# A change to a kernel

A Trainium2 kernel in raw Bass. Each change is traced through the code before it is run; then its result is given, and at the end why.

## The inputs

From the reference program:

~~~python
D_MODEL = 1024
BATCH = 1
SEQ = 512
DEPTH = 1
GDN_HEADS = 8
GDN_HEAD_DIM = 128
GDN_WIDTH = GDN_HEADS * GDN_HEAD_DIM
SSD_HEADS = 16
SSD_HEAD_DIM = 64
SSD_WIDTH = SSD_HEADS * SSD_HEAD_DIM
SSD_GROUPS = 2
SSD_STATE = 128
BC_WIDTH = SSD_GROUPS * SSD_STATE
MIX_WIDTH = GDN_WIDTH + SSD_WIDTH
CONV_K = 7
CHUNK = 64
N_EXPERTS = 16
EXPERT_FF = 512
EC_FACTOR = 2
EPS = 1e-6
DT_MIN = 1e-3
DT_MAX = 0.1
CONV_CH = 3 * GDN_WIDTH + SSD_WIDTH + 2 * BC_WIDTH
GATE_CH = GDN_WIDTH + SSD_WIDTH
SCALAR_CH = 4 * GDN_HEADS + 2 * SSD_HEADS
PROJ_OUT = CONV_CH + GATE_CH + SCALAR_CH
F32 = jnp.float32
DEPTH_2 = 2
N_META = 16
HEAD_DIM = 64
N_Q_HEADS = 8
N_KV_HEADS = 2
GROUP = N_Q_HEADS // N_KV_HEADS
ATTN_WIDTH = N_Q_HEADS * HEAD_DIM
KV_WIDTH = N_KV_HEADS * HEAD_DIM
WINDOW = 128
BLOCK = 128
CONV_CH_2 = D_MODEL // 2
CONV_WIDTH = 31
N_BUCKETS = 32
MAX_DISTANCE = 128
D_FF = 2816
N_EXPERTS_2 = 8
TOP_K = 2
D_EXPERT = 1408
N_DENSE = (DEPTH_2 + 1) // 2
N_MOE = DEPTH_2 // 2
def setup_inputs(seed=0):
    out = dict(first_inputs(seed))
    for name, value in second_inputs(seed + 1).items():
        if name != "x":
            out[name + "_2"] = value
    return out
def setup_inputs(seed=0):
    import zlib
    import numpy as np
    out = dict(_drawn_inputs(seed))
    spreads = {}
    factors = {'conv_b': 3.436,
     'gdn_norm_w': 4.659,
     'ssd_D': 6.439,
     'ssd_norm_w': 3.305,
     'norm2_w': 3.162,
     'conv_b_2': 7.308,
     'conv_ln_g_2': 8.0,
     'conv_ln_b_2': 8.0,
     'sinks_2': 21.462,
     'rel_bias_2': 3.278}
    for name, (base, spread) in spreads.items():
        noise = np.random.default_rng([zlib.crc32(name.encode()), seed]).standard_normal(out[name].shape)
        drawn = base * np.exp(spread * noise) if base else spread * noise
        out[name] = __import__('jax').numpy.asarray(drawn.astype(out[name].dtype))
    for name, factor in factors.items():
        out[name] = (out[name] * factor).astype(out[name].dtype)
    return out
~~~

## The kernel

This version passes the check below. Parts that the changes do not touch are left out, as marked.

~~~python
from contextlib import ExitStack
import numpy as np
import concourse.bass as bass
from concourse import mybir
F32 = mybir.dt.float32
ACT = mybir.ActivationFunctionType
ALU = mybir.AluOpType
AX = mybir.AxisListType
P = 128
BANK = 512
SEQ, D = 512, 1024
TILES = SEQ // P
DK = D // P
# ... lines 14 to 33 left out
def level_constants():
# ... lines 35 to 38 left out
    for lev in range(5):
        b = r >> lev
        low = (b[:, None] % 2 == 1) & (b[None, :] == b[:, None] - 1)
# ... lines 42 to 44 left out
class Core:
# ... lines 46 to 48 left out
    def sem(self, name):
        self.n += 1
        self.sems.append(self.sem_ctx.enter_context(self.nc.semaphore(f"{name}_{self.n}")))
        return self.sems[-1]
# ... lines 53 to 72 left out
    def __init__(self, eng, sem, base=0):
        self.eng, self.sem, self.base, self.n = eng, sem, base, 0
# ... lines 75 to 96 left out
        def rows(t):
            return slice(t * P, (t + 1) * P)
# ... lines 99 to 168 left out
def project_first(core, A, weights, prefetched):
# ... lines 170 to 177 left out
    with ExitStack() as ctx:
        sb = lambda name, *shape: core.sb(ctx, name, [P, *shape])
        w, w_landed = weights.buf, weights.landed
        scal_w, rows = prefetched.scal_w, prefetched.scal_rows
        taps = sb("taps", CCH, TAPS + 1)
        padded = sb("padded", 2, SEQ + 2 * PAD)
        mixed = sb("mixed", 2, SEQ)
# ... lines 185 to 194 left out
        sums = core.ps(ctx, "sums", [P, BANK])
# ... lines 196 to 207 left out
        with core.block() as block:
# ... lines 209 to 224 left out
            def _(pe):
# ... lines 226 to 240 left out
                def turn(n):
                    m = n - V0
                    pe.wait_ge(activated, n + 1)
                    if m >= 2:
                        pe.wait_ge(moved, m - 1)
                    elif m == 0:
                        pe.wait_ge(line_out, 1)
                    for t in range(TILES):
                        last = pe.transpose(turned[:, m % 2, tl(t)], core.chan[:, n, tl(t)], ident)
                    last.then_inc(transposed, 1)
# ... lines 251 to 418 left out
class GateWeights:
    RING = 3
    KH = DK // 2
# ... lines 422 to 427 left out
        self.core = core
# ... lines 429 to 435 left out
        g, half = divmod(piece, 2)
# ... lines 437 to 457 left out
def gated_delta(core, A, gate_weights):
    FIRST, INNER = 4, 6
    Q = P // 4
    W = 2 * TILES * Q
    with ExitStack() as ctx:
# ... lines 463 to 470 left out
        small = core.hid[:, TILES, :].rearrange("p (n d c) -> p n d c", d=2, c=P)
        st, rest, uu = (small[:, n, :, :] for n in range(3))
        pxy = core.ps(ctx, "pxy", [P, 2, W])
        px, py = pxy[:, 0, :], pxy[:, 1, :]
# ... lines 475 to 484 left out
        low = shapes[:, 0:(FIRST + 1) * 2 * Q].rearrange("p (l d c) -> p l d c", l=FIRST + 1, d=2)
# ... lines 486 to 975 left out
def ssd_and_output(core, A, gate_weights, route):
# ... lines 977 to 982 left out
    with ExitStack() as ctx:
        sb = lambda name, *shape: core.sb(ctx, name, [P, *shape])
        KH = DK // 2
# ... lines 986 to 1022 left out
        transposed, out_made, out_read, moved_a, moved_v, y_scaled, blanked, cleared = (
# ... lines 1024 to 1065 left out
        with core.block() as block:
# ... lines 1067 to 1139 left out
            def _(pe):
# ... lines 1141 to 1201 left out
                def turn(k):
                    if k == 0:
                        pe.wait_ge(o_gated, TILES)
                        pe.wait_ge(exped, QUARTERS)
                    if k == DK // 2:
                        pe.wait_ge(o_gated, GATES)
                    if k == DK:
                        pe.wait_ge(y_scaled, TILES * SG)
                    if k >= 2:
                        pe.wait_ge(moved_a if k % 2 == 0 else moved_v, k // 2)
                    src = core.o_acc if k < DK else core.y_acc
                    for t in range(TILES):
                        last = pe.transpose(turned[:, k % 2, tl(t)], src[:, t, k % DK * P:(k % DK + 1) * P], ident)
                    last.then_inc(transposed, 1)
# ... lines 1216 to 1508 left out
        self.rows = core.sb(ctx, "slot_rows", [P, 2, D])
# ... lines 1510 to 1513 left out
def expert_choice_route(core, route, choice, weights):
    with ExitStack() as ctx:
# ... lines 1516 to 1533 left out
        Q = P // TILES
# ... lines 1535 to 1632 left out
        py, po = (core.ps(ctx, s, [P, 2, BANK]) for s in ("py", "po"))
# ... lines 1634 to 1751 left out
                def add(j):
                    for half in range(2):
                        for t in range(TILES):
                            n = (2 * j + half) * TILES + t
                            dve.wait_ge(o_made, n + 1)
                            h = core.hid[:, t, half * BANK:(half + 1) * BANK]
                            dve.tensor_tensor(h, h, po[:, n % 2, :], ALU.add).then_inc(o_read, 1)
# ... lines 1759 to 1770 left out
        core.feat = core.sb(ctx, "feat", [P, DK, SEQ])
        core.wr = core.sb(ctx, "wr", [P, DK, NE])
# ... lines 1773 to 1805 left out
META, NTOK = 16, SEQ + 16
HALF = NTOK // 2
LAYERS = 2
QH, KVH, HD, CC, CW = 8, 2, 64, 512, 31
CCK = CC // P
BUCKETS, MAX_DIST, WINDOW = 32, 128, 128
MASKED = -1.0e30
ALPHA = (2 * LAYERS) ** 0.25
LN_EPS = 1e-5
DFF, NX, DX = 2816, 8, 1408
FC, XC = DFF // P, DX // P
# ... lines 1817 to 1821 left out
def row_cols(t):
    return slice(META + t * P, META + (t + 1) * P) if t < TILES else slice(0, META)
# ... lines 1824 to 1840 left out
        self.core, self.A, self.scratch = core, A, A["scratch"]
        self.columns_in, self.tables_in = core.sem("columns_in"), core.sem("tables_in")
    def load(self, sp):
        core = self.core
# ... lines 1845 to 1852 left out
class TokenNorm:
    def __init__(self, core, ctx, A, which, rows, feat):
        sb = lambda name, *shape: core.sb(ctx, name, [P, *shape])
        self.core, self.rows, self.feat = core, rows, feat
        self.src = A["norm_rows"][which:which + 1, :]
        self.gb, self.stats, self.mv, self.rt = sb("gb", 2, D), sb("stats", len(rows), 2, 6), sb("mv", len(rows), 2), sb("rt", len(rows), 2)
# ... lines 1859 to 1863 left out
    def take_stats(self, dve, n, half):
        t, r = self.rows[n]
        dve.bn_stats(self.stats[0:r, n, half, :], self.core.hid[0:r, t, half * BANK:(half + 1) * BANK]).then_inc(self.measured, 1)
    def center(self, dve, n, mean_square=None, taken=None):
        t, r = self.rows[n]
        h, mv, rt = self.core.hid[0:r, t, :], self.mv[0:r, n, :], self.rt[0:r, n, :]
        dve.wait_ge(self.measured, taken or 2 * n + 2)
        dve.bn_aggr(mv, self.stats[0:r, n, :, :].rearrange("p a s -> p (a s)")).then_inc(self.joined, 1)
        dve.wait_ge(self.joined, n + 1)
        if mean_square is None:
            dve.tensor_scalar(rt[:, 0:1], mv[:, 1:2], LN_EPS, None, ALU.add).then_inc(self.spread_made, 1)
        else:
            dve.scalar_tensor_tensor(out=rt[:, 0:1], in0=mean_square, scalar=LN_EPS, in1=mv[:, 1:2],
                                     op0=ALU.mult, op1=ALU.add).then_inc(self.spread_made, 1)
        dve.wait_ge(self.gains_in, 16)
        dve.scalar_tensor_tensor(out=h, in0=h, scalar=mv[:, 0:1], in1=self.gb[0:r, 0, :],
                                 op0=ALU.subtract, op1=ALU.mult).then_inc(self.scaled, 1)
# ... lines 1881 to 1885 left out
    def finish(self, dve, n):
        t, r = self.rows[n]
        h, rt = self.core.hid[0:r, t, :], self.rt[0:r, n, :]
        self.invert(dve, n)
        dve.wait_ge(self.inverse, n + 1)
        dve.wait_ge(self.scaled, n + 1)
        dve.scalar_tensor_tensor(out=h, in0=h, scalar=rt[:, 1:2], in1=self.gb[0:r, 1, :],
                                 op0=ALU.mult, op1=ALU.add).then_inc(self.normed, 1)
    def normalize(self, dve, n, mean_square=None, taken=None):
        self.center(dve, n, mean_square, taken)
        self.finish(dve, n)
# ... lines 1897 to 1900 left out
    def turn(self, pe, n, banks):
        t, r = self.rows[n]
        pe.wait_ge(self.normed, n + 1)
        if n:
            pe.wait_ge(self.moved, n)
        for k in range(DK):
            last = pe.transpose(banks[k // 4][:, (k % 4) * r:(k % 4 + 1) * r], self.core.hid[0:r, t, k * P:(k + 1) * P],
                                self.core.cst[0:r, ID0:ID0 + r])
        last.then_inc(self.transposed, 1)
# ... lines 1910 to 1916 left out
def enter_second_block(core, A, loads):
    with ExitStack() as ctx:
        rows = [(TILES, META)] + ROWS[:TILES]
        norm = TokenNorm(core, ctx, A, 0, rows, core.feat)
# ... lines 1921 to 1924 left out
        banks = [turned[:, 0, :], turned[:, 1, :]]
        meta_in, gain_in, squared, meaned, entered = (core.sem(x) for x in "meta_in gain_in squared meaned entered".split())
        centred, deviated, rooted, inverse, scaled = (core.sem(x) for x in "centred deviated rooted inverse scaled".split())
        with core.block() as block:
            @block.sync
            def _(sp):
                sp.dma_start(g[:, :], A["final_norm"].to_broadcast([P, D])).then_inc(gain_in, 16)
                sp.dma_start(core.hid[0:META, TILES, :], A["meta"]).then_inc(meta_in, 16)
# ... lines 1933 to 1935 left out
            def _(act):
                for t in range(TILES):
                    if t >= 2:
                        act.wait_ge(squared, t - 1)
                    act.activation(sq[:, t % 2, :], core.hid[:, t, :], ACT.Square, accum_out=stat[:, 0, t:t + 1]).then_inc(squared, 1)
# ... lines 1941 to 1959 left out
            def _(dve):
# ... lines 1961 to 1968 left out
                def finish(t):
                    h = core.hid[:, t, :]
                    dve.wait_ge(norm.gains_in, 16)
                    dve.wait_ge(deviated, t + 1)
                    dve.scalar_tensor_tensor(out=h, in0=h, scalar=stat[:, 3, t:t + 1], in1=norm.gb[:, 0, :],
                                             op0=ALU.add, op1=ALU.mult).then_inc(scaled, 1)
                    dve.wait_ge(rooted, t + 1)
                    dve.reciprocal(stat[:, 5, t:t + 1], stat[:, 5, t:t + 1]).then_inc(inverse, 1)
                    dve.wait_ge(inverse, t + 1)
                    dve.wait_ge(scaled, t + 1)
                    dve.scalar_tensor_tensor(out=h, in0=h, scalar=stat[:, 5, t:t + 1], in1=norm.gb[:, 1, :],
                                             op0=ALU.mult, op1=ALU.add).then_inc(norm.normed, 1)
# ... lines 1981 to 1990 left out
class ProjectionWeights:
    def __init__(self, core, ctx, A, i, lead_in=None):
        self.src = A["w_in_2"][i]
        self.buf = (core.lead, core.sb(ctx, "w", [P, 4, DK * P]))
        self.landed = (lead_in or core.sem("w_landed"), core.sem("w_landed"))
# ... lines 1996 to 2006 left out
def project_and_attend(core, A, i, weights, mix_in):
# ... lines 2008 to 2023 left out
    with ExitStack() as ctx:
# ... lines 2025 to 2038 left out
        (projected, taken, v_made, v_out, gated, own, padded, s_made, s_read, soft_own, maxed, exped, inv, scaled, t_made,
         t_out, o_made, o_out, centred, squared, rooted, inverse, normed, silu) = (core.sem(x) for x in (
# ... lines 2041 to 2066 left out
        with core.block() as block:
# ... lines 2068 to 2095 left out
            def _(pe):
                def chunk_half(n, g, c, half, part=None):
                    if n >= RINGS and not part:
                        pe.wait_ge(taken, n - RINGS + 1)
# ... lines 2100 to 2110 left out
                def column_sums(n0, src):
                    for half in range(2):
                        n = n0 + half
                        pe.wait_ge(taken, n - RINGS + 1)
# ... lines 2115 to 2131 left out
                def turn(u, m):
                    hk, nq, q0, keys = units[u]
                    at, nk = sum(k[1] for k in keys[:m]), keys[m][1]
                    if moves[0]:
                        pe.wait_ge(t_out, moves[0])
                    for j in range(G):
                        last = pe.transpose(ptr[0:nk, j * nq:(j + 1) * nq], s[0:nq, u % 2, slot(j), at:at + nk], ident[0:nq, 0:nq])
                    last.then_inc(t_made, 1)
                    moves[0] += 1
# ... lines 2141 to 2190 left out
            def _(act):
                def take(n, dst, f, half):
                    act.wait_ge(projected, n + 1)
                    act.activation(dst[:, cols(half)], ring[:, n % RINGS, 0:HALF], f).then_inc(taken, 1)
# ... lines 2195 to 2220 left out
                act.activation(core.v_tok[0:META, 4, :], ps[0:META, 1, 0:P], ACT.Copy).then_inc(v_out, 1)
# ... lines 2222 to 2224 left out
                act.wait_ge(taken, SUMS)
                act.sem_inc(taken, 1)
                for c in range(CCK):
                    act.wait_ge(centred, CCK + c + 1)
                    if c == CCK - 1:
                        act.wait_ge(taken, SUMS + 1)
                        act.sem_inc(taken, 1)
                    act.activation(sq[:, c, :], core.conv[:, c, :], ACT.Square).then_inc(squared, 1)
                for h in range(EARLY, EARLY + 2):
                    gate(h)
                for half in range(2):
                    n = SQUARES + half
                    act.wait_ge(projected, n + 1)
                    act.activation(rt[:, cols(half)], ring[:, n % RINGS, 0:HALF], ACT.Sqrt, scale=1.0 / CC, bias=eps).then_inc(taken, 1)
                act.wait_ge(taken, SQUARES + 2)
# ... lines 2240 to 2242 left out
                for u, (hk, nq, q0, keys) in enumerate(units):
                    last_part = 2 * upto(u)
                    for m, (k0, nk, _) in enumerate(keys):
# ... lines 2246 to 2260 left out
                    act.activation(core.attn[:, hk * 2:hk * 2 + 2, q0:q0 + nq],
                                   po[:, 0:2 * nq].rearrange("p (c q) -> p c q", c=2), ACT.Copy).then_inc(o_out, 1)
                    if u == len(units) - 4:
                        for c in range(CCK):
                            act.wait_ge(normed, c + 1)
                            act.activation(core.conv[:, c, :], core.conv[:, c, :], ACT.Silu, scale=param(c, 0), bias=param(c, 1)
                                           ).then_inc(silu, 1)
            @block.vector
            def _(dve):
                for c in range(CCK):
                    dve.wait_ge(taken, 2 * (4 + c) + 2)
# ... lines 2272 to 2276 left out
                with dve.Fori(0, CCK // 2) as r:
                    done = r * (2 * CW)
                    for j in range(CW):
                        for e in range(2):
                            c = r * 2 + e
                            src = glu[:, bass.ds(c, 1), :].rearrange("p a n -> p (a n)")
                            out = core.conv[:, bass.ds(c, 1), :].rearrange("p a n -> p (a n)")
# ... lines 2284 to 2290 left out
                for half in range(2):
                    n = SUMS + half
                    dve.wait_ge(projected, n + 1)
                    for c in range(CCK):
                        x = core.conv[:, c, cols(half)]
# ... lines 2296 to 2300 left out
                for u, (hk, nq, q0, keys) in enumerate(units):
# ... lines 2302 to 2304 left out
                    bias_meta = core.bias_m if nq == META else core.bias_n if len(keys) > 2 else core.bias_0
# ... lines 2306 to 2308 left out
                    last = dve.scalar_tensor_tensor(out=pairs(s[0:nq, u % 2, :, 0:META]), in0=meta(u), scalar=scale,
                                                    in1=pairs(bias_meta[0:nq, heads, 0:META]), op0=ALU.mult, op1=ALU.add)
                    if width > META:
                        last = dve.scalar_tensor_tensor(out=pairs(s[0:nq, u % 2, :, META:width]),
                                                        in0=main(u)[:, :, :, 2 * P + META - width:], scalar=scale,
                                                        in1=pairs(core.bias_n[0:nq, heads, 2 * META + 2 * P - width:]),
                                                        op0=ALU.mult, op1=ALU.add)
                    last.then_inc(s_read, 1)
                    dve.wait_ge(s_read, u + 1)
                    sink = core.sinks[0:nq, i * QH + hk * G:i * QH + (hk + 1) * G]
                    steps.mark(dve.tensor_reduce(x[:, 0, :], s[0:nq, u % 2, :, 0:width], AX.X, ALU.max))
                    steps.wait()
                    steps.mark(dve.tensor_tensor(x[:, 0, :], x[:, 0, :], sink, ALU.max))
                    steps.wait()
                    dve.tensor_tensor(x[:, 1, :], sink, x[:, 0, :], ALU.subtract)
                    dve.tensor_scalar(x[:, 2, :], x[:, 0, :], -1.0, None, ALU.mult).then_inc(maxed, 1)
                    dve.wait_ge(exped, u + 1)
                    steps.mark(dve.tensor_tensor(x[:, 4, :], x[:, 3, :], x[:, 1, :], ALU.add))
                    steps.wait()
                    dve.reciprocal(x[:, 5, :], x[:, 4, :]).then_inc(inv, 1)
                    if u == 0:
                        dve.wait_ge(rooted, 1)
                        dve.reciprocal(rt, rt).then_inc(inverse, 1)
                        dve.wait_ge(inverse, 1)
                        for c in range(CCK):
                            dve.tensor_tensor(core.conv[:, c, :], core.conv[:, c, :], rt, ALU.mult).then_inc(normed, 1)
def mix_layer(core, A, i, mix_in, loads=None):
    with ExitStack() as ctx:
        sb = lambda name, *shape: core.sb(ctx, name, [P, *shape])
        early = core.vg[:, 0:DK // 2 * 2 * CCK * P].rearrange("p (m a c x) -> p m a c x", m=DK // 2, a=2, c=CCK)
        late = sb("late", DK // 2, 2, CCK, P)
        wo = sb("wo", DK, D)
# ... lines 2341 to 2349 stand in the diff
        def cols(half):
# ... lines 2351 to 2360 stand in the diff
                sp.dma_start(late[:, :, :, :, :].rearrange("p m a c x -> p m (a c x)"),
                             A["w_mix_2"][i, DK // 2:].rearrange("m p x -> p m x")).then_inc(late_in, 16)
                sp.dma_start(wo[:, :, :], A["w_out_2"][i].rearrange("(k p) n -> p k n", p=P)).then_inc(wo_in, 16)
                norm.load(sp)
                if loads:
                    loads(sp)
            @block.tensor
            def _(pe):
                pe.wait_ge(mix_in, 16)
                for m in range(DK):
                    if m >= 2:
                        pe.wait_ge(gated_c, m - 1)
                    if m == DK // 2:
                        pe.wait_ge(late_in, 16)
                    wp = (early, late)[m // (DK // 2)]
                    for a, src in enumerate((core.attn, core.conv)):
                        for half in range(2):
                            for c in range(CCK):
# ... lines 2379 to 2400 stand in the diff
                for m in range(DK):
                    for g in (m, DK + m):
                        act.activation(core.gates[:, g, live], core.gates[:, g, live], ACT.Sigmoid).then_inc(opened, 1)
                for n in range(len(norm.rows)):
                    norm.root(act, n)
                    if n:
                        norm.move(act, n - 1, banks)
                norm.move(act, len(norm.rows) - 1, banks)
            @block.vector
            def _(dve):
                for m in range(DK):
                    dve.wait_ge(made, m + 1)
                    dve.wait_ge(opened, 2 * m + 2)
                    dve.tensor_tensor(halves(core.gates[:, m, live]), pp[:, m % 2, 0, :, 0:H], halves(core.gates[:, m, live]),
# ... lines 2415 to 2442 stand in the diff
    for g in range(4):
        if g:
            dve.wait_ge(summed, turn * 3 + g)
        dve.scalar_tensor_tensor(out=h, in0=h, scalar=1.0 if g else ALPHA, in1=parts[quarter(g), :],
                                 op0=ALU.mult, op1=ALU.add).then_inc(summed if g < 3 else out, 1)
def load_dense(core, A, sp, landed):
    for b in range(2):
        sp.dma_start(core.lead[:, 2 * b:2 * b + 2, :].rearrange("p a x -> p (a x)"),
                     A["ffn_up_2"][b:b + 1].rearrange("c p x -> p (c x)")).then_inc(landed[0], 16)
def dense_ffn(core, A, w_in, weights):
    KH = DK // 2
    PAIRS2 = FC // 2
    (G_P1, U_P1, G_P2, U_P2, G_P6, U_P6, G_P5, U_P5, G_P7, U_P7, G_P3, U_P3, G_P4, U_P4) = range(14)
    PRODUCTS = 14
    GATE, UP = 0, 1
    (C1_G, C1_U, C2_G, C2_U, C5_G, C5_U) = range(6)
    COPIES = 6
    (S11_G, S11_U, S22_G, S22_U, S12_G, S12_U) = range(6)
    SUMS = 6
    (O11, O22, O12, O21) = range(4)
    OPENED = 4
    (H22, H1, H21) = range(3)
    HIDDEN = 3
    with ExitStack() as ctx:
        sb = lambda name, *shape: core.sb(ctx, name, [P, *shape])
        hm = sb("hm", FC, NTOK)
        wd0 = sb("wd0", FC, BANK)
        norm = TokenNorm(core, ctx, A, 2, [(TILES, META)] + ROWS[:TILES], core.feat)
        kept = norm.gb[:, :, :].rearrange("p a d -> p (a d)")
        wd_in = [core.sem("wd_in") for _ in range(2)]
        down, out, summed, small_made, small_out = (core.sem(x) for x in "down out summed small_made small_out".split())
        wdv = A["ffn_down_2"].rearrange("(f p) n -> p f n", p=P)
        def low(ap):
            return ap[:, 0:KH, 0:HALF]
        x11, x12 = core.feat[:, 0:KH, 0:HALF], core.feat[:, 0:KH, HALF:]
        x21, x22 = core.feat[:, KH:, 0:HALF], core.feat[:, KH:, HALF:]
# ... lines 2479 to 2483 left out
        with ExitStack() as up:
            w_second = core.sb(up, "w_second", [P, 4, DK * P])
            sums_w = core.sb(up, "sums_w", [P, 3, 2, KH * P])
            sums_x = core.sb(up, "sums_x", [P, 3, KH, HALF])
            pp = core.ps(up, "pp", [P, 8, BANK])
            product, copied, added, opened, hidden, w_summed, x_summed = (
                core.sem(x) for x in "product copied added opened hidden w_summed x_summed".split())
            w = [buf[:, :, :].rearrange("p (m a) x -> p m a x", m=2) for buf in (core.lead, w_second)]
            t1, t2, t4 = (sums_x[:, n, :, :] for n in range(3))
            t3 = x12
            def weight(r, m, j):
                return w[r % 2][:, m, :, j * KH * P:(j + 1) * KH * P]
            def s1(r):
                return sums_w[:, 0, :, :]
            def s2(r):
                return sums_w[:, 1, :, :]
            def s3(r):
                return weight(r, 1, 0)
            def s4(r):
                return sums_w[:, 2, :, :]
            def bank_x(r, a):
                return pp[:, 2 * a + r % 2, 0:HALF]
            def bank_y(a):
                return pp[:, 4 + a, 0:HALF]
            def bank_z(a):
                return pp[:, 6 + a, 0:HALF]
            with core.block() as block:
                @block.sync
                def _(sp):
# ... lines 2513 to 2517 left out
                    for r in range(2, PAIRS2):
                        sp.wait_ge(product, PRODUCTS * (r - 1))
# ... lines 2520 to 2524 left out
                def _(pe):
                    def multiply(bank, lhs, rhs, a, begin):
                        for k in range(KH):
                            last = pe.matmul(bank, lhs[:, a, k * P:(k + 1) * P], rhs[:, k, :], start=begin and k == 0,
                                             stop=k == KH - 1, skip_group_check=True)
                        last.then_inc(product, 1)
                    for r in range(PAIRS2):
                        pe.wait_ge(w_in[r % 2], 16 * (r // 2 + 1) + (16 if r % 2 == 0 else 0))
                        if r >= 2:
                            pe.wait_ge(opened, OPENED * (r - 2) + O21 + 1)
                            pe.wait_ge(hidden, HIDDEN * (r - 2) + H21 + 1)
                        for a in (GATE, UP):
                            multiply(bank_x(r, a), weight(r, 0, 0), x11, a, True)
                        if r:
                            pe.wait_ge(added, SUMS * (r - 1) + S11_U + 1)
                        for a in (GATE, UP):
                            multiply(bank_y(a), weight(r, 0, 1), x21, a, True)
                        pe.wait_ge(w_summed, 4 * r + 2)
# ... lines 2543 to 2546 left out
                        for a, c in ((GATE, S12_G), (UP, S12_U)):
                            if r:
                                pe.wait_ge(added, SUMS * (r - 1) + c + 1)
                            multiply(bank_z(a), s1(r), t1, a, True)
                        pe.wait_ge(w_summed, 4 * r + 4)
# ... lines 2552 to 2559 left out
                        for a, c in ((GATE, S22_G), (UP, S22_U)):
                            pe.wait_ge(added, SUMS * r + c + 1)
                            multiply(bank_x(r, a), weight(r, 1, 1), t4, a, False)
                @block.scalar
                def _(act):
                    def copy(r, j, dst, bank):
                        act.wait_ge(product, PRODUCTS * r + j + 1)
                        act.activation(dst, bank, ACT.Copy).then_inc(copied, 1)
                    for r in range(PAIRS2):
# ... lines 2569 to 2572 left out
                        act.wait_ge(added, SUMS * r + S11_G + 1)
                        act.activation(c1[GATE], c1[GATE], ACT.Silu).then_inc(opened, 1)
# ... lines 2575 to 2578 left out
                        act.wait_ge(added, SUMS * r + S22_G + 1)
                        act.activation(c5[GATE], c5[GATE], ACT.Silu).then_inc(opened, 1)
                        act.wait_ge(added, SUMS * r + S12_G + 1)
                        act.activation(c2[GATE], c2[GATE], ACT.Silu).then_inc(opened, 1)
                        act.wait_ge(product, PRODUCTS * r + G_P4 + 1)
                        if r:
                            act.wait_ge(hidden, HIDDEN * (r - 1) + H21 + 1)
                        act.activation(open21, bank_x(r, GATE), ACT.Silu).then_inc(opened, 1)
                @block.vector
                def _(dve):
                    def sum_weights(r, steps):
                        for n in steps:
                            if n == 0:
                                dve.wait_ge(w_in[r % 2], 16 * (r // 2 + 1) + (16 if r % 2 == 0 else 0))
                                if r:
                                    dve.wait_ge(product, PRODUCTS * (r - 1) + U_P3 + 1)
                                dve.tensor_tensor(s1(r), weight(r, 1, 0), weight(r, 1, 1), ALU.add).then_inc(w_summed, 1)
                            else:
                                dve.wait_ge(w_summed, 4 * r + n)
                                out, x, y = {1: (s2(r), s1(r), weight(r, 0, 0)), 2: (s4(r), weight(r, 0, 1), s2(r)),
                                             3: (s3(r), weight(r, 0, 0), weight(r, 1, 0))}[n]
                                dve.tensor_tensor(out, x, y, ALU.subtract).then_inc(w_summed, 1)
                    def sum_inputs():
                        for n, (out, x, y) in enumerate(((t1, x12, x11), (t2, x22, t1), (t3, x22, x12), (t4, x21, t2))):
                            if n:
                                dve.wait_ge(x_summed, n)
                            dve.tensor_tensor(out, x, y, ALU.subtract).then_inc(x_summed, 1)
                    def add(r, j, c, dst, bank):
                        dve.wait_ge(product, PRODUCTS * r + j + 1)
                        dve.wait_ge(copied, COPIES * r + c + 1)
                        dve.tensor_tensor(dst, dst, bank, ALU.add).then_inc(added, 1)
                    def open_and(r, o, s):
                        dve.wait_ge(opened, OPENED * r + o + 1)
                        dve.wait_ge(added, SUMS * r + s + 1)
# ... lines 2613 to 2615 left out
                    for r in range(PAIRS2):
# ... lines 2617 to 2628 left out
                        dve.wait_ge(opened, OPENED * r + O21 + 1)
                        dve.wait_ge(product, PRODUCTS * r + U_P4 + 1)
                        dve.tensor_tensor(hm[:, 2 * r + 1, 0:HALF], open21, bank_x(r, UP), ALU.mult).then_inc(hidden, 1)
# ... lines 2632 to 2638 left out
        banks = [turned[:, a, :] for a in range(2)]
        with core.block() as block:
# ... lines 2641 to 2646 left out
            def _(pe):
                for half in range(2):
# ... lines 2649 to 2652 left out
                    last.then_inc(small_made, 1)
# ... lines 2654 to 2670 left out
            def _(dve):
                for half in range(2):
                    dve.wait_ge(small_made, half + 1)
                    add_quarters(dve, core.hid[0:META, TILES, half * BANK:(half + 1) * BANK], pm[:, half, :], summed, half, small_out)
                    dve.wait_ge(small_out, half + 1)
# ... lines 2676 to 2704 left out
class ExpertUnits:
    def __init__(self, core, ctx, A, tables):
# ... lines 2707 to 2709 left out
        self.landed = [core.sem("part_landed") for _ in range(PARTS)]
        self.scattered = core.sem("scattered")
        self.router, self.row, self.route_in = tables.router, tables.row, tables.landed
        self.rows, self.rows_in = core.sb(ctx, "rows", [P, BANK]), core.sem("rows_in")
        self.share = core.sb(ctx, "share", [P, TILES, UT])
        self.first = core.sb(ctx, "first", [P, TILES, UT])
        self.xg = core.sb(ctx, "xg", [P, DK, UT])
        self.shared, self.first_found, self.first_turned = core.sem("shared"), core.sem("first_found"), core.sem("first_turned")
# ... lines 2718 to 2735 left out
def route_top_two(core, A, place, weight, units, weights):
    with ExitStack() as ctx:
# ... lines 2738 to 2756 left out
        made, lt_out, own, exped, counted, ranked = (core.sem(x) for x in "made lt_out own exped counted ranked".split())
        logits = pl[:, 0:P].rearrange("p (t q) -> p t q", t=TILES)[:, :, 0:NX]
        sums = pc[:, 0:(TILES + 1) * NX].rearrange("p (t e) -> p t e", e=NX)
        before, count = sums[:, 0:TILES, :], sums[:, TILES, :]
        ones, ident = core.cst[:, ONE0:ONE0 + P], core.cst[:, ID0:ID0 + P]
        Q = P // TILES
        px = core.ps(ctx, "px", [P, BANK])
        SELECTED = 4 + 2 * TILES + 1 + 2 + 1
        with core.block() as block:
# ... lines 2766 to 2769 left out
            def _(pe):
# ... lines 2771 to 2775 left out
                last.then_inc(made, 1)
                pe.wait_ge(lt_out, TILES)
                pe.transpose(pl[:, 0:P], lt[:, :], ident).then_inc(made, 1)
# ... lines 2779 to 2797 left out
            def _(dve):
# ... lines 2799 to 2806 left out
                dve.wait_ge(made, 1)
                for t in range(TILES):
                    dve.tensor_copy(lt[Q * t:Q * t + NX, :], pr[Q * t:Q * t + NX, 0:P]).then_inc(lt_out, 1)
                dve.wait_ge(made, 2)
# ... lines 2811 to 2819 left out
                dve.tensor_tensor(wt[:, 0, :], top[:, :, 1], top[:, :, 0], ALU.subtract).then_inc(ranked, 1)
# ... lines 2821 to 2836 left out
                dve.tensor_tensor(weights.first[:, :, :], weights.first[:, :, :], hit[:, :, :], ALU.add).then_inc(weights.first_found, 1)
# ... lines 2838 to 2856 left out
            def _(pool):
                for a in range(2):
                    pool.wait_ge(counted, 2 + a)
                    for t in range(TILES):
                        pool.indirect_dma_start(out=A["moe_rows"], out_offset=bass.IndirectOffsetOnAxis(ap=place[:, t, a:a + 1], axis=0),
                                                in_=core.hid[:, t, :], in_offset=None).then_inc(weights.scattered, 16)
def expert_ffn(core, A, place, weight, units, weights, result):
    with ExitStack() as ctx:
        sb = lambda name, *shape: core.sb(ctx, name, [P, *shape])
        gu, down = weights.gu, weights.down
        rows, rows_in, load_rows = weights.rows, weights.rows_in, weights.load_rows
# ... lines 2868 to 2873 left out
        norm = TokenNorm(core, ctx, A, 4, ROWS[:TILES], None)
# ... lines 2875 to 2882 left out
        px, py = (core.ps(ctx, x, [P, BANK]) for x in ("px", "py"))
# ... lines 2884 to 2896 left out
        with core.block() as block:
# ... lines 2898 to 2962 left out
            def _(pe):
# ... lines 2964 to 3026 left out
                for t in range(TILES):
                    if t >= 2:
                        pe.wait_ge(combined, 2 * TILES + t - 1)
                    for h in range(2):
                        added = pe.matmul(pgu[:, t % 2 * 2 + h, :], share_t[half(h), t * P:(t + 1) * P], y[half(h), :], start=True, stop=True)
                    added.then_inc(last_added, 1)
            @block.vector
            def _(dve):
# ... lines 3035 to 3042 left out
                def unit(s, final=False):
                    def multiply(q):
                        n, c0 = QCOLS[q], q * QCOLS[0]
                        dve.wait_ge(silu, s * 2 + q + 1)
                        dve.wait_ge(part_done[2 * q + 1], s + 1)
                        dve.tensor_tensor(hm[:, c0:c0 + n], sg[:, q, 0:n], pgu[:, 2 * q + 1, 0:n], ALU.mult).then_inc(multiplied, 1)
# ... lines 3049 to 3088 left out
                def finish(t):
                    h = core.hid[:, t, :]
                    dve.wait_ge(norm.gains_in, 16)
                    dve.wait_ge(squared, t + 1)
                    dve.scalar_tensor_tensor(out=h, in0=h, scalar=moment[:, 1, t:t + 1], in1=norm.gb[:, 0, :],
                                             op0=ALU.add, op1=ALU.mult).then_inc(scaled, 1)
                    dve.wait_ge(rooted, t + 1)
                    dve.reciprocal(moment[:, 3, t:t + 1], moment[:, 3, t:t + 1]).then_inc(inverse, 1)
                    dve.wait_ge(inverse, t + 1)
                    dve.wait_ge(scaled, t + 1)
                    dve.scalar_tensor_tensor(out=h, in0=h, scalar=moment[:, 3, t:t + 1], in1=norm.gb[:, 1, :],
                                             op0=ALU.mult, op1=ALU.add).then_inc(norm.normed, 1)
# ... lines 3101 to 3109 left out
        core.feat = sb("feat", DK, NTOK)
        core.cols2 = sb("cols2", LAYERS * C2L + 1)
        core.sinks = sb("sinks", LAYERS * QH)
# ... lines 3113 to 3156 left out
        core = Core(nc, ctx)
        core.cst = core.sb(ctx, "cst", [P, NCONST])
        core.cols = core.sb(ctx, "cols", [P, NCOL1])
        core.hid = core.sb(ctx, "hid", [P, TILES + 1, D])
# ... lines 3161 to 3168 left out
def lay_out(inputs):
    a = {k: np.asarray(v) for k, v in inputs.items()}
    one = np.ones((P, 1), np.float32)
    conv = np.concatenate([a["conv_w"][0], a["conv_b"]], axis=0)
# ... lines 3173 to 3241 left out
~~~

## The check

Each version is built for the chip and then run in the instruction-level simulator with its race detector on. The run must end, and the outputs must be finite and agree with the reference within bounds. A version can fail by a data race, a semaphore race, a deadlock, NaN or inf, wrong values, a read of memory that it has not written, or a refusal by the build. The simulator fills memory that was never written with NaN and refuses most reads of bytes that still belong to an earlier tile. The race detector takes semaphore waits and drains, with what follows from them, as order. Queue order serves between TensorE's matmuls and transposes, except in the row-tile case below; on another engine it does not order a compute instruction's write after an earlier compute instruction's read, whatever the distance. It also counts as data races, when nothing orders them, two engines on one PSUM bank and 32-partition quadrant, reads included; two matmuls from different row tiles of one tiling mode into one bank and quadrant; and two Pool instructions in which different Q7 cores both read or both write the same 16 partitions, the cores being counted from each operand's start partition. A wait on an engine's compute instruction covers its earlier compute instructions. Most reads of SBUF or PSUM bytes last written under another tensor's name are refused, padding included.

## Change 1, to the kernel above

~~~diff
--- before.py
+++ after.py
@@ -2341,9 +2341,9 @@
         mixed = core.feat
         norm = TokenNorm(core, ctx, A, 1 + 2 * i, ([] if i else [(TILES, META)]) + ROWS[:TILES], core.feat)
         pp = core.ps(ctx, "pp", [P, 2, 2, 2, BANK])
-        (late_in, wo_in, opened, made, gated_a, gated_c, added, out_made, out_read, small_made, small_sum, small_out) = (
-            core.sem(x) for x in ("late_in wo_in opened made gated_a gated_c added out_made out_read small_made small_sum "
-                                  "small_out").split())
+        (late_in, wo_in, opened, made, gated_a, gated_c, added, out_made, out_read, small_made, small_sum, small_out, in_summed,
+         w_summed) = (core.sem(x) for x in ("late_in wo_in opened made gated_a gated_c added out_made out_read small_made "
+                                            "small_sum small_out in_summed w_summed").split())
         base = META if i else 0
         H = (NTOK - base) // 2
         live = slice(base, NTOK)
@@ -2351,10 +2351,35 @@
             return slice(base + half * H, base + (half + 1) * H)
         def halves(ap):
             return ap.rearrange("p (a n) -> p a n", a=2)
-        outs = [(t, half) for t in range(TILES) for half in range(2)]
+        KH = DK // 2
+        (P1, P2, P6, P5, P7, P3, P4) = range(7)
+        PRODUCTS = 7
+        PAIRS2 = TILES // 2
         small = [] if i else range(2)
         first = 0 if i else 1
         banks = [pp[:, a, 1, 1, :] for a in range(2)]
+        low = [pp[:, 1, a, 0, :] for a in range(2)]
+        w11, w12, w21, w22 = (wo[:, k * KH:(k + 1) * KH, n * BANK:(n + 1) * BANK] for k in range(2) for n in range(2))
+        t1, t2 = (core.vg[:, n * KH * BANK:(n + 1) * KH * BANK].rearrange("p (k n) -> p k n", k=KH) for n in range(2))
+        t3 = w12
+        t4 = core.attn[:, :, 0:BANK]
+        sums = (core.conv[:, :, 0:3 * P], late[:, :, 0, 0:3, :].rearrange("p m c x -> p m (c x)"))
+        def block_of(r, a, k):
+            return mixed[:, k * KH:(k + 1) * KH, row_cols(2 * r + a)]
+        def s1(r):
+            return sums[r][:, :, 0:P]
+        def s2(r):
+            return sums[r][:, :, P:2 * P]
+        def s3(r):
+            return block_of(r, 1, 0)
+        def s4(r):
+            return sums[r][:, :, 2 * P:3 * P]
+        def bank_x(r):
+            return pp[:, r, 0, 0, :]
+        def bank_y(r):
+            return pp[:, r, 1, 0, :]
+        def bank_z(r):
+            return pp[:, r, 0, 1, :]
         with core.block() as block:
             @block.sync
             def _(sp):
@@ -2379,22 +2404,51 @@
                                 last = pe.matmul(pp[:, m % 2, a, half, 0:H], wp[:, m % (DK // 2), a, c, :],
                                                  src[:, c, cols(half)], start=c == 0, stop=c == CCK - 1)
                     last.then_inc(made, 1)
+                def multiply(bank, lhs, rhs, begin):
+                    for k in range(KH):
+                        last = pe.matmul(bank, lhs[:, k, :], rhs[:, k, :], start=begin and k == 0, stop=k == KH - 1,
+                                         skip_group_check=True)
+                    last.then_inc(out_made, 1)
                 pe.wait_ge(wo_in, 16)
-                pe.wait_ge(added, DK)
-                for half in small:
-                    for k in range(DK):
-                        last = pe.matmul(pp[quarter(k % 4), half, 0, 1, :], mixed[:, k, row_cols(TILES)],
-                                         wo[:, k, half * BANK:(half + 1) * BANK], start=k < 4, stop=k >= DK - 4)
-                    last.then_inc(small_made, 1)
-                for n, (t, half) in enumerate(outs):
-                    if n >= 4:
-                        pe.wait_ge(out_read, n - 3)
-                    for k in range(DK):
-                        last = pe.matmul(pp[:, n % 2, n // 2 % 2, 0, :], mixed[:, k, row_cols(t)],
-                                         wo[:, k, half * BANK:(half + 1) * BANK], start=k == 0, stop=k == DK - 1)
-                    last.then_inc(out_made, 1)
-                    if half and first + t:
-                        norm.turn(pe, first + t - 1, banks)
+                pe.wait_ge(gated_c, DK - 1)
+                pe.wait_ge(added, KH)
+                for r in range(PAIRS2):
+                    n = first + 2 * r
+                    if r:
+                        pe.wait_ge(gated_c, DK)
+                        if small:
+                            pe.wait_ge(small_out, 2)
+                    multiply(bank_x(r), block_of(r, 0, 0), w11, True)
+                    if r == 0:
+                        pe.wait_ge(added, DK)
+                    multiply(bank_y(r), block_of(r, 0, 1), w21, True)
+                    if r == 0:
+                        for half in small:
+                            for k in range(DK):
+                                last = pe.matmul(low[half][quarter(k % 4), :], mixed[:, k, row_cols(TILES)],
+                                                 wo[:, k, half * BANK:(half + 1) * BANK], start=k < 4, stop=k >= DK - 4)
+                            last.then_inc(small_made, 1)
+                    pe.wait_ge(in_summed, 4 * r + 2)
+                    pe.wait_ge(w_summed, 2)
+                    pe.wait_ge(out_read, PRODUCTS * r + P1 + 1)
+                    multiply(bank_x(r), s2(r), t2, False)
+                    if r:
+                        norm.turn(pe, n - 2, banks)
+                    multiply(bank_z(r), s1(r), t1, True)
+                    if r:
+                        norm.turn(pe, n - 1, banks)
+                    pe.wait_ge(in_summed, 4 * r + 4)
+                    pe.wait_ge(w_summed, 3)
+                    pe.wait_ge(out_read, PRODUCTS * r + P6 + 1)
+                    multiply(bank_x(r), s3(r), t3, False)
+                    pe.wait_ge(out_read, PRODUCTS * r + P5 + 1)
+                    multiply(bank_z(r), s4(r), w22, False)
+                    if r == 0 and small:
+                        norm.turn(pe, 0, banks)
+                    pe.wait_ge(w_summed, 4)
+                    pe.wait_ge(out_read, PRODUCTS * r + P7 + 1)
+                    multiply(bank_x(r), block_of(r, 1, 1), t4, False)
+                norm.turn(pe, first + TILES - 2, banks)
                 norm.turn(pe, first + TILES - 1, banks)
             @block.scalar
             def _(act):
@@ -2415,28 +2469,77 @@
                                       ALU.mult).then_inc(gated_a, 1)
                     dve.tensor_tensor(halves(core.gates[:, DK + m, live]), pp[:, m % 2, 1, :, 0:H], halves(core.gates[:, DK + m, live]),
                                       ALU.mult).then_inc(gated_c, 1)
-                for half in small:
-                    dve.wait_ge(small_made, half + 1)
-                    add_quarters(dve, core.hid[0:META, TILES, half * BANK:(half + 1) * BANK], pp[:, half, 0, 1, :],
-                                 small_sum, half, small_out)
-                    dve.wait_ge(small_out, half + 1)
-                    norm.take_stats(dve, 0, half)
-                if small:
-                    norm.normalize(dve, 0)
-                for n, (t, half) in enumerate(outs):
-                    dve.wait_ge(out_made, n + 1)
-                    h = core.hid[:, t, half * BANK:(half + 1) * BANK]
-                    dve.scalar_tensor_tensor(out=h, in0=h, scalar=ALPHA, in1=pp[:, n % 2, n // 2 % 2, 0, :],
-                                             op0=ALU.mult, op1=ALU.add).then_inc(out_read, 1)
-                    dve.wait_ge(out_read, n + 1)
-                    norm.take_stats(dve, first + t, half)
-                    if half:
-                        norm.normalize(dve, first + t)
+                def rows(r, a, half):
+                    return core.hid[:, 2 * r + a, half * BANK:(half + 1) * BANK]
+                def begin(r, j, h, bank):
+                    dve.wait_ge(out_made, PRODUCTS * r + j + 1)
+                    dve.scalar_tensor_tensor(out=h, in0=h, scalar=ALPHA, in1=bank, op0=ALU.mult, op1=ALU.add).then_inc(out_read, 1)
+                def add(r, j, h, bank):
+                    dve.wait_ge(out_made, PRODUCTS * r + j + 1)
+                    dve.wait_ge(out_read, PRODUCTS * r + j)
+                    dve.tensor_tensor(h, h, bank, ALU.add).then_inc(out_read, 1)
+                def stats(r, j, n, half):
+                    dve.wait_ge(out_read, PRODUCTS * r + j + 1)
+                    norm.take_stats(dve, n, half)
+                for r in range(PAIRS2):
+                    n = first + 2 * r
+                    begin(r, P1, rows(r, 0, 0), bank_x(r))
+                    if r:
+                        norm.finish(dve, n - 1)
+                    add(r, P2, rows(r, 0, 0), bank_y(r))
+                    if r == 0:
+                        for half in small:
+                            dve.wait_ge(small_made, half + 1)
+                            add_quarters(dve, core.hid[0:META, TILES, half * BANK:(half + 1) * BANK], low[half],
+                                         small_sum, half, small_out)
+                    begin(r, P6, rows(r, 0, 1), bank_x(r))
+                    begin(r, P5, rows(r, 1, 1), bank_z(r))
+                    if r == 0 and small:
+                        dve.wait_ge(small_out, 2)
+                        for half in small:
+                            norm.take_stats(dve, 0, half)
+                        norm.center(dve, 0)
+                    stats(r, P2, n, 0)
+                    add(r, P7, rows(r, 1, 1), bank_x(r))
+                    if r == 0 and small:
+                        norm.finish(dve, 0)
+                    add(r, P3, rows(r, 0, 1), bank_z(r))
+                    stats(r, P7, n + 1, 1)
+                    stats(r, P3, n, 1)
+                    norm.normalize(dve, n, taken=2 * n + 3)
+                    begin(r, P4, rows(r, 1, 0), bank_x(r))
+                    stats(r, P4, n + 1, 0)
+                    norm.center(dve, n + 1)
+                norm.finish(dve, first + TILES - 1)
             @block.gpsimd
             def _(pool):
                 for m in range(DK):
                     pool.wait_ge(gated_c, m + 1)
                     pool.tensor_tensor(mixed[:, m, live], core.gates[:, m, live], core.gates[:, DK + m, live], ALU.add).then_inc(added, 1)
+                    if m == KH:
+                        pool.wait_ge(wo_in, 16)
+                        pool.wait_ge(made, KH)
+                        pool.tensor_tensor(t1, w12, w11, ALU.subtract).then_inc(w_summed, 1)
+                    elif m == KH + 1:
+                        pool.wait_ge(w_summed, 1)
+                        pool.tensor_tensor(t2, w22, t1, ALU.subtract).then_inc(w_summed, 1)
+                pool.wait_ge(added, DK)
+                pool.wait_ge(made, DK)
+                for r in range(PAIRS2):
+                    for n, (out, x, y, f) in enumerate(((s1(r), block_of(r, 1, 0), block_of(r, 1, 1), ALU.add),
+                                                        (s2(r), s1(r), block_of(r, 0, 0), ALU.subtract),
+                                                        (s3(r), block_of(r, 0, 0), block_of(r, 1, 0), ALU.subtract),
+                                                        (s4(r), block_of(r, 0, 1), s2(r), ALU.subtract))):
+                        if n:
+                            pool.wait_ge(in_summed, 4 * r + n)
+                        pool.tensor_tensor(out, x, y, f).then_inc(in_summed, 1)
+                    if r == 0:
+                        if small:
+                            pool.wait_ge(small_made, 2)
+                        pool.wait_ge(w_summed, 2)
+                        pool.tensor_tensor(t3, w22, w12, ALU.subtract).then_inc(w_summed, 1)
+                        pool.wait_ge(w_summed, 3)
+                        pool.tensor_tensor(t4, w21, t2, ALU.subtract).then_inc(w_summed, 1)
 def quarter(g, rows=META):
     return slice(g * (P // 4), g * (P // 4) + rows)
 def add_quarters(dve, h, parts, summed, turn, out):
~~~

### Trace

1. The hunks, in order.
- Semaphores: `in_summed` and `w_summed` are added. The name string has 14 words and the tuple has 14 targets.
- Views: `low` = banks (1,0,0) and (1,1,0) of `pp`; `bank_x(r)`=(r,0,0), `bank_y(r)`=(r,1,0), `bank_z(r)`=(r,0,1). Also `w11..w22` on `wo`, `t1,t2` in `core.vg`, `t3`=`w12`, `t4` in `core.attn`, `sums` in `core.conv` and `late`, and `s3` in `mixed`.
- PE: seven block products per pair of token tiles, with the small product and `norm.turn` moved between them.
- DVE: `begin`/`add`/`stats` replace the output loop, and `center`/`finish` are split.
- Pool: weight sums and input sums are added after and inside the gating loop.

2. Shapes. `w..` are [P,4,512]. `t1,t2` split `vg` columns 0:4096 into two [P,4,512]. `t4` is `attn[:, :, 0:512]`, with CCK=4 and NTOK=528 columns, so [P,4,512]. `sums[0]` is [P,4,384]. `late[:, :, 0, 0:3, :]` has adjacent c and x, giving [P,4,384]. `lhs[:,k,:]` is [128,128] and `rhs[:,k,:]` is [128,512], one bank of output. Every Pool operand is fp32 in SBUF. Only views are added, so SBUF and PSUM do not grow.

3. Algebra. A is `block_of(r,a,k)`, B is `w`. S1=A21+A22, S2=S1-A11, S3=A11-A21, S4=A12-S2; T1=B12-B11, T2=B22-T1, T3=B22-B12, T4=B21-T2. The generator has k outermost, so `w12` is k=0, n=1, as needed. `bank_x` holds P1, P1+P6, +P7, +P4 in turn; `bank_z` holds P5, then P5+P3.
- rows(0,0) = αh+P1+P2.
- rows(0,1) = αh+(P1+P6)+(P5+P3).
- rows(1,1) = αh+P5+(P1+P6+P7).
- rows(1,0) = αh+P1+P6+P7+P4.
All four match Winograd's form, with the sign of T4 reversed and P4 added.

4. Product numbering. PE issues x, y, x, z, x, z, x as P1=0, P2=1, P6=2, P5=3, P7=4, P3=5, P4=6. DVE increments `out_read` in the same order. At r=1 the base is 7, so P6 waits for 8 and P4 waits for 12.

5. Is a partial sum overwritten while DVE reads the bank? In `bank_x`, P6 waits `out_read` 1, P7 waits 3 (P6 read) and P4 waits 5 (P7 read). In `bank_z`, P3 waits 4 (P5 read). Each DVE read waits `out_made` for its own product, and the next write to that bank is held by one of these waits. The Trainium skill (PSUM) says a `first_mm` clears bits only over its own bank and quadrants, and allows a synchronised read in mid-group. Only P1 and P5 carry start, and the transposes use (0,1,1) and (1,1,1). The accumulation survives.

6. Entry from gating. The last gating products are m=6 in half 0 of `pp` and m=7 in half 1. `pe.wait_ge(gated_c, DK - 1)` frees half 0 for `bank_x(0)`, and `added` 4 covers k=0..3 of `mixed`. Could the small product enter half 1 too early? It follows `pe.wait_ge(added, DK)`, whose eighth increment follows Pool's wait on `gated_c` 8. The second pair's banks overlap `low`: `bank_x(1)`=`low[0]`, `bank_y(1)`=`low[1]`. `pe.wait_ge(small_out, 2)` closes that after both quarter sums. For i=1 `gated_c` 8 suffices.

7. Do the reused SBUF buffers still have readers? `early` lies in `vg` 0:4096 and is read for m=0..3; Pool writes `t1` after `made` 4. `attn`, `conv` and `late` are read through m=7; Pool waits `made` 8 before its first sum. `late_in` and the DMA behind `early` were awaited by PE before those products. `wo_in` is awaited by Pool itself. No view crosses to another tensor's name. Could `loads(sp)` write them? SP issues it with no wait on `made`, so a load into `early`, `attn`, `conv` or `late` would already have raced with the gating products. What it writes is left out, apart from `load_dense`, which fills `core.lead`.

8. In-place targets. `t3` overwrites `w12`. Its raw readers are `t1` on Pool (wait `w_summed` 2 covers it) and the small product, half 1 (`pool.wait_ge(small_made, 2)`). No block product names raw `w12`. `s3` overwrites A21: its raw Pool reader S1 is covered by `in_summed` 4r+2, and PE never multiplies by raw A21; the small product uses columns 0:16 only. `t4` reads `w21` and `t2` after `w_summed` 3. Both pairs share `t1..t4`, which are not rewritten at r=1.

9. Input sums. At r=0 `in_summed` reaches 4, at r=1 it reaches 8. PE waits 2 before P6/P5, 4 before P7/P3, then 6 and 8. S1(1) has no `in_summed` wait of its own, but it writes `late` and reads tile 3, whose producers were awaited by `added` 8. The Trainium skill (GPSIMD) warns that consecutive Pool instructions are no barrier between cores; each operand starts at partition 0, so each core keeps its own partitions, and each dependent step has a wait besides.

10. `mixed` is `core.feat`, also the target of `norm.move`. The move's body is left out, and its columns are taken as the row's. Tile 0 and 1 rows are turned at r=1, after PE passed `in_summed` 4 and all of pair 0's products. Pair 1 touches tiles 2,3, turned only after its P4. The meta turn follows the small product and targets columns 0:16. No live block is overwritten.

11. Normalisation counts, i=0. Small stats give `measured` 2 and center(0) waits 2. Row 1 takes counts 3 and 5, row 2 takes 4 and 6. `taken=2*n+3` is 5 for row 1; center(2) waits its default 6. At r=1, rows 3 and 4 use 9 and 10. For i=1, row 0 waits 3, row 1 waits 4, row 2 waits 7, row 3 waits 8. Centers and finishes each run in ascending order, so `joined`, `scaled` and `normed` hold.

12. Do ACT, PE and DVE lock, given ACT's order root(0), root(1), move(0), root(2), move(1), ...? For i=0:
- PE stops at turn(0) after P3. DVE has P7 available, so finish(0) needs only root(0).
- DVE then normalizes row 1 with root(1), while PE issues P4.
- At r=1, turn(1) needs `moved` 1: move(0) follows root(1).
- turn(2) needs finish(2), which comes after begin P1 and needs root(2), plus `moved` 2, supplied after turn(1).
- root(3) follows move(1); move(2) needs turn(2), already issued before P7; root(4) follows.
- finish(4), then turn(3) and turn(4), complete.
For i=1, finish(1) needs only root(1); turn(0) and turn(1) release move(0), root(2), move(1), root(3). Turns run 0..4 or 0..3, one each. No cycle appears.

13. DVE hazards on `hid`. `add(P2)` waits `out_read` 7r+1, `add(P7)` waits 7r+4 and `add(P3)` waits 7r+5; each covers its earlier `begin`. Stats wait on the final add of their half. `center` rewrites h only after `measured` covers both halves' stats. Pool's weight sums need `small_made`, which PE gives before waiting `in_summed`, so that pair does not lock either.

14. Numerical risk: one Winograd level in fp32 enlarges rounding slightly before the top-two routing. No printed line shows a margin, so a small chance of divergence remains.

15. Weighing. No fault was found. The riskiest accesses are `t3` over `w12`, closed by `pool.wait_ge(small_made, 2)`, and `bank_x(1)` over `low[0]`, closed by `pe.wait_ge(small_out, 2)`. The forecast is a pass, with residual risk in rounding and in the left-out move and load bodies.

Verdict before the run: it passes the check (chance of passing: 88 in 100).

### Result

The version passed the check. It also gave the right result on a Trainium2 chip.

## Why change 1 passed

A near version deadlocked:

~~~text
DeadlockException: Deadlock detected!
simulate(): machine quiescent with 33 timeline(s) still parked — deadlock:
  core 0 I-12810: parked on SemWait { wait: SyncWait { sync_type: semaphore, id: 108, ant_name: Some("normed_357"), wait_mode: sem_ge_imm, wait_value: Some(1), wait_reg: None }, receive_overhead_ns: 29 }
  core 0 I-12936: parked on SemWait { wait: SyncWait { sync_type: semaphore, id: 112, ant_name: Some("spread_made_353"), wait_mode: sem_ge_imm, wait_value: Some(2), wait_reg: None }, receive_overhead_ns: 8 }
[cut]
~~~

From that version to this one:

~~~diff
--- before.py
+++ after.py
@@ -2436,5 +2436,5 @@
                         norm.turn(pe, n - 2, banks)
                     multiply(bank_z(r), s1(r), t1, True)
-                    if n:
+                    if r:
                         norm.turn(pe, n - 1, banks)
                     pe.wait_ge(in_summed, 4 * r + 4)
@@ -2444,4 +2444,6 @@
                     pe.wait_ge(out_read, PRODUCTS * r + P5 + 1)
                     multiply(bank_z(r), s4(r), w22, False)
+                    if r == 0 and small:
+                        norm.turn(pe, 0, banks)
                     pe.wait_ge(w_summed, 4)
                     pe.wait_ge(out_read, PRODUCTS * r + P7 + 1)
~~~

The change could most easily have broken in the order of PE turns against DVE finishes for the metadata row. With `small` non-empty, `first` is 1, so n is 1 at r=0.

The near version's `if n:` therefore issued `norm.turn(pe, 0, banks)` before P7. That turn waits for `normed` 1, which comes from `norm.finish(dve, 0)`. DVE reaches that finish only after `add(r, P7, ...)`, which waits for `out_made` 5. PE would give that fifth increment only past the turn, so the two wait on each other.

The message fits. I-12810 is parked on `normed_357` at 1, likely that turn. I-12936 is parked on `spread_made_353` at 2, likely ACT's root for row 1, whose center DVE never reaches.

Here `if r:` skips the early turn, and `if r == 0 and small:` issues turn 0 after P7 and P3. P7 needs only `in_summed` 4, `w_summed` 3 and `out_read` 3, none of which depends on `normed`. The deciding rule comes from the code: PE must issue the product that DVE consumes before `finish(0)` ahead of waiting for that finish.

The trace in hindsight. The forecast was right. Step 12 decided it: it put turn 0 after P3 and found P7 available for `finish(0)`.

Step 5 is false in "Only P1 and P5 carry start": P2 is issued with `begin` True as well, and the small product starts on k<4. Both go to banks apart from the open `bank_x(0)` and `bank_z(0)`, so its conclusion stands.

Step 13 is false in "Pool's weight sums need `small_made`": `t1` and `t2` are formed earlier without it; `t3` waits for it and `t4` follows `t3`.

Steps 7, 10 and 12 lean on left-out bodies: `loads`, `move` and `root`. The pass and the right chip result settle step 14's rounding doubt for the tested inputs.

To carry over. When a transpose or other consumer is moved between products on PE, check that every product DVE must read before signalling that consumer is issued ahead of its wait, in the first trip with each value of `first`.
